# A change to a kernel

A Trainium2 kernel in raw Bass. Each change is traced through the code before it is run; then its result is given, and at the end why.

## The inputs

From the reference program:

~~~python
D_MODEL = 2048
BATCH = 1
SEQ = 256
DEPTH = 1
DEC_BATCH = 1
DEC_SEQ = 64
PAST_LEN = 256
CHUNK = 64
Q_BLOCK = 128
ATT_HEADS = 8
ATT_HD = 64
ATT_WIDTH = ATT_HEADS * 2 * ATT_HD
ROPE_DIM = ATT_HD // 4
ROPE_THETA = 500000.0
SSM_WIDTH = D_MODEL - ATT_WIDTH
SSM_P = 16
SSM_GROUPS = SSM_WIDTH // SSM_P
SSM_N = 64
DT_MIN = 0.001
DT_MAX = 0.1
IN_WIDTH = 3 * ATT_WIDTH + SSM_WIDTH
PEER_HEADS = 8
PEER_KEYS = 128
PEER_EXPERTS = PEER_KEYS * PEER_KEYS
PEER_QDIM = 256
PEER_HALF = PEER_QDIM // 2
PEER_TOPK = 16
PEER_BLOCK = 128
EPS = 1e-6
NEG_INF = -1e30
kernel_name = 'hymba_diffattn_s5_peer_stream_step'
~~~

The reference program's inputs, by name, type and shape:

~~~text
x_prompt: float32 [1, 256, 2048]
x_sample: float32 [1, 64, 2048]
cache_k: float32 [1, 1, 256, 8, 2, 64]
cache_v: float32 [1, 1, 256, 8, 128]
state_ssm_re: float32 [1, 1, 64, 64]
state_ssm_im: float32 [1, 1, 64, 64]
norm1_g: float32 [1, 2048]
w_in: float32 [1, 2048, 4096]
q_norm_g: float32 [1, 64]
k_norm_g: float32 [1, 64]
lambda_q1: float32 [1, 64]
lambda_k1: float32 [1, 64]
lambda_q2: float32 [1, 64]
lambda_k2: float32 [1, 64]
subln_g: float32 [1, 128]
ssm_a_re: float32 [1, 64, 64]
ssm_a_im: float32 [1, 64, 64]
ssm_log_dt: float32 [1, 64]
ssm_b_re: float32 [1, 64, 64, 16]
ssm_b_im: float32 [1, 64, 64, 16]
ssm_c_re: float32 [1, 64, 16, 64]
ssm_c_im: float32 [1, 64, 16, 64]
ssm_d: float32 [1, 1024]
w_glu: float32 [1, 1024, 1024]
b_glu: float32 [1, 1024]
w_out: float32 [1, 2048, 2048]
norm2_g: float32 [1, 2048]
w_peer_q: float32 [1, 2048, 2048]
peer_keys: float32 [1, 8, 2, 128, 128]
peer_u: float32 [1, 16384, 2048]
peer_v: float32 [1, 16384, 2048]
~~~

## The kernel

This version passes the check below. Parts that the changes do not touch are left out, as marked.

~~~python
import math
import numpy as np
import concourse.bass as bass
from concourse import mybir
from contextlib import ExitStack
F32 = mybir.dt.float32
F32R = mybir.dt.float32r
BF16 = mybir.dt.bfloat16
U32 = mybir.dt.uint32
I32 = mybir.dt.int32
ALU = mybir.AluOpType
ACT = mybir.ActivationFunctionType
AX = mybir.AxisListType
P = 128
D = 2048
T_PROMPT, T_SAMPLE = 256, 64
T = T_PROMPT + T_SAMPLE
TILES = [(0, 128), (128, 128), (256, 64)]
NT = len(TILES)
DC = D // P
COLS = 512
BLOCK = 2048
HEADS, HD = 8, 64
PAST = 256
SSM_W, SSM_P, GROUPS, SSM_N = 1024, 16, 64, 64
GP = GROUPS // 2
STEP = 8
CH_PROMPT, CH_SAMPLE = T_PROMPT // STEP, T_SAMPLE // STEP
CH = CH_PROMPT + CH_SAMPLE
# ... lines 30 to 33 left out
SLOTS = 4
SECTIONS = 4
SEC = PK // SECTIONS
TOK = T // SEC
# ... lines 38 to 45 left out
def build(nc, io):
    ctx = ExitStack()
    def sb(name, shape, dt=F32):
        return ctx.enter_context(nc.sbuf_tensor(name, shape, dt))
    def sem(name):
        return ctx.enter_context(nc.semaphore(name))
    with ctx:
        ARENA = 43590
        ring = sb("ring", [P, SLOTS, BLOCK])
        ident = sb("ident", [P, P])
# ... lines 56 to 59 left out
        with ExitStack() as front:
            xT = front.enter_context(nc.sbuf_tensor("xT", [P, DC, T], F32))[:, :, :]
        with ExitStack() as front:
            front.enter_context(nc.sbuf_tensor("arena_before_xn2T", [P, 12288], F32))
            xn2T = front.enter_context(nc.sbuf_tensor("xn2T", [P, DC, T], F32))[:, :, :]
            front.enter_context(nc.sbuf_tensor("arena_before_gates", [P, 23184 - 17408], F32))
# ... lines 66 to 70 left out
        psum = ctx.enter_context(nc.psum_tensor("psum", [P, 8, COLS], F32))
# ... lines 72 to 78 left out
        def at(word, *dims):
            n = math.prod(dims)
            assert word + n <= ARENA, (word, dims)
            r = arena[:, word:word + n]
            if len(dims) == 2:
                return r.rearrange("p (a b) -> p a b", a=dims[0])
            if len(dims) == 3:
                return r.rearrange("p (a b c) -> p a b c", a=dims[0], b=dims[1])
            return r
        def spread(ap, *shape):
            return ap.broadcast_to(list(shape))
# ... lines 90 to 94 left out
        skip = stat(GROUPS)
        lam_in = stat(4, HD)
        ssq, var, rstd = stat(NT), stat(NT), stat(NT)
        nlam = stat(1)
        lam2 = stat(2)
        mx, nb, z, rz = stat(2, 2), stat(2, 2), stat(2, 2), stat(2, 2)
        hs, hv, hr = stat(32), stat(32), stat(32)
        x_tok = at(5120, NT, D)
        proj = at(5120, 4, NT, 1024)
        sq_full = at(17408, D)
        WX = [at(17408, GP, 128), at(21504, GP, 128)]
        tmp_big = at(0, GP, 128)
# ... lines 107 to 111 left out
        bcin = at(25600, 4, 512)
        nci = at(27648, 512)
        AJR, AJI = at(28160, 8, GP), at(28416, 8, GP)
        CA = [at(29696, GP, 128), at(25600, GP, 128)]
        tmp_ca = [at(33792, GP, 128), at(37888, GP, 128)]
        k7 = at(42016, 1024)
        Tm = at(33792, STEP, 1024)
        mask = at(43040, 2, 256)
        dmask = at(43552, 16)
        qkT = at(0, 16, T)
        ckT, cv = at(5120, HEADS, PAST), at(7168, 2, 1024)
        sm = at(9216, 2, 2, T)
        wT = at(10496, 2, 3, 128)
        o_tok = at(11264, NT, 1024)
        sq_head = at(5120, 2048)
# ... lines 127 to 132 stand in the diff
        WTs = at(42016, 2, 512)
        HP = at(0, CH + 2, 2 * GP)
        t1, t2 = at(16896, 2, 64), at(17024, 2, 64)
        HCt = at(2688, 2 * GP, CH)
        Y = at(17408, STEP * 1024)
        y_tok = at(25600, NT, 1024)
        z_tok = at(17408, NT, 1024)
        bglu = at(20480, 1024)
        x2 = at(0, NT, D)
# ... lines 142 to 162 left out
        GM = ex(10240, SEC * T).rearrange("p (i t) -> p i t", i=SEC)
# ... lines 164 to 166 left out
        eqA = [ex(27840 + 160 * i, 160, BF16).rearrange("p (a b) -> p a b", a=TOK) for i in range(2)]
        iT, jT = ex(28160, 160, BF16), ex(28320, 160, BF16)
        gpart = ex(28480, 480, BF16).rearrange("p (a b) -> p a b", a=3)
        x3 = ex(0, NT * D).rearrange("p (a b) -> p a b", a=NT)
        def a_block(s):
            return B_EXP + 2 * SEC * s
        def b_block(s, half):
# ... lines 174 to 180 stand in the diff
            ovar ostd o_ready x_in xs ug_tr ug wt_tr wt f_mm f_out hp hc h_out y_mm y_gl y_save y_in
            yT_tr y_hi y_lo glu_mm glu_b glu_s s_ready mix_tr mix_hi mix_lo x_re out_mm out_x bg
            ssq2 var2 std2 xn2 tr2 xn2T keys x_hi pq_mm qT sc_mm sc_out gmx gex picks pick_tr pickT
            x_lo w_hi w_lo w_used one eq gs_mm gs_out h_g e_w g_lo g_hi e_o e_acc x_sv x_bk fin_tr fin y_out dve act pool rec""".split()
        S = {n: sem(n) for n in names}
        class Chain:
            def __init__(self, eng, name):
                self.eng, self.sem, self.n = eng, S[name], 0
            def add(self, ins):
                self.n += 1
                ins.then_inc(self.sem, 1)
            def wait(self):
                self.eng.wait_ge(self.sem, self.n)
            def __call__(self, ins):
                self.add(ins)
                self.wait()
# ... lines 197 to 207 left out
        def _(sp):
            for n, (t0, r) in enumerate(TILES):
                sp.dma_start(x_tok[0:r, n, :], io["x"][t0:t0 + r, :]).then_inc(S[f"x{n}"], 16)
            def turn(source, first, base, i, free=True):
                for s in range(SLOTS):
                    src = io[source][bass.ds(i * SLOTS + (first + s), 1)].rearrange("o p n -> (o p) n")
                    if free:
                        sp.wait_ge(S["w_lo"], i * (4 * SLOTS) + 4 * (base + s - SLOTS + 1))
                    sp.dma_start(ring[:, s, :], src).then_inc(S[f"slot{s}"], 16)
            turn("w_in", 0, B_IN, 0, free=False)
            with sp.Fori(1, N_IN // SLOTS // 2) as i:
                turn("w_in", 0, B_IN, i)
            sp.wait_ge(S["in_out"], 2 * NT)
            for n, (t0, r) in enumerate(TILES):
                sp.dma_start(io["u_tmp"][t0:t0 + r, :], proj[0:r, 0, n, :]).then_inc(S["u_saved"], 16)
# ... lines 223 to 234 stand in the diff
            sp.dma_start(ckT, io["cache_k"]).then_inc(S["cache"], 16)
            for b in range(2):
                sp.dma_start(cv[:, b, :], io["cache_v"][b * P:(b + 1) * P, :]).then_inc(S["cache"], 16)
            sp.wait_ge(S["pv"], NT * HEADS)
            sp.wait_ge(S["v_out"], 16 * NT)
            sp.dma_start(X[0:CH, :], io["u_tmp"].rearrange("(c i) n -> c (i n)", i=STEP)).then_inc(S["xs"], 16)
            with sp.Fori(0, N_OUT // SLOTS) as i:
                turn("w_out", 0, B_OUT, i)
            turn("w_pq", 0, B_PQ, 0)
            sp.wait_ge(S["out_x"], 12)
            for n, (t0, r) in enumerate(TILES):
                sp.dma_start(io["x_tmp"][t0:t0 + r, :], x2[0:r, n, :]).then_inc(S["x_sv"], 16)
# ... lines 247 to 253 left out
            sp.wait_ge(S["g_lo"], 2 * PK)
            sp.wait_ge(S["x_sv"], 16 * NT)
            for n, (t0, r) in enumerate(TILES):
                sp.dma_start(x3[0:r, n, :], io["x_tmp"][t0:t0 + r, :]).then_inc(S["x_bk"], 16)
            for n, (t0, r) in enumerate(TILES):
                sp.wait_ge(S["fin"], 4 * (n + 1))
                sp.dma_start(io["y"][t0:t0 + r, :], x3[0:r, n, :]).then_inc(S["y_out"], 16)
            sp.wait_ge(S["y_out"], 16 * NT)
        @block.gpsimd
        def _(pool):
            for dst, src in S5IN:
                pool.dma_start(dst, src).then_inc(S["s5in"], 16)
# ... lines 266 to 273 left out
            pool.wait_ge(S["in_out"], 8 * NT)
            pool.dma_start(mask, io["mask"]).then_inc(S["mask"], 16)
            pool.wait_ge(S["s5w"], 1)
            four = (P, GP, STEP, SSM_P)
            def cols(ap):
                return ap.rearrange("p g (j n) -> p g j n", j=STEP)
            def steps(ap):
                return spread(ap.rearrange("p j g -> p g j").unsqueeze(3), *four)
            def chans(ap):
                return spread(ap.rearrange("p (g n) -> p g n", g=GP).unsqueeze(2), *four)
            rr, ri, cre, cim, ncim = steps(AJR), steps(AJI), chans(bcin[:, 2, :]), chans(bcin[:, 3, :]), chans(nci)
            pool.tensor_tensor(cols(CA[0]), rr, cre, ALU.mult).then_inc(S["ca"], 1)
            pool.tensor_tensor(cols(tmp_ca[0]), ri, cim, ALU.mult).then_inc(S["ca"], 1)
            pool.wait_ge(S["ca"], 2)
            pool.tensor_tensor(CA[0], CA[0], tmp_ca[0], ALU.subtract).then_inc(S["ca"], 1)
            pool.tensor_tensor(cols(tmp_ca[1]), ri, cre, ALU.mult).then_inc(S["ca"], 1)
# ... lines 290 to 301 stand in the diff
            pool.wait_ge(S["hp"], 1)
            pool.dma_start(io["states"][:, 0, :], HP[:, CH_PROMPT, :]).then_inc(S["h_out"], 16)
            pool.dma_start(io["states"][:, 1, :], HP[:, CH + 1, :]).then_inc(S["h_out"], 16)
            pool.wait_ge(S["y_gl"], 16)
            pool.dma_start(io["y_tmp"].rearrange("(c i) n -> c (i n)", i=STEP), Y[0:CH, :]).then_inc(S["y_save"], 16)
            pool.wait_ge(S["y_save"], 16)
            for n, (t0, r) in enumerate(TILES):
                pool.dma_start(y_tok[0:r, n, :], io["y_tmp"][t0:t0 + r, :]).then_inc(S["y_in"], 16)
            pool.dma_start(bglu, io["b_glu"].partition_broadcast(P)).then_inc(S["bg"], 16)
            pool.wait_ge(S["h_out"], 32)
            pool.wait_ge(S["y_mm"], 16)
            for n, (t0, r) in enumerate(TILES):
                pool.dma_start(x2[0:r, n, :], io["x"][t0:t0 + r, :]).then_inc(S["x_re"], 16)
            pool.dma_start(keys, io["keys"]).then_inc(S["keys"], 16)
            low_parts(B_GLU, B_EXP + 2 * PK)
        @block.scalar
        def _(act):
            chain = Chain(act, "act")
            for dst, src in CONSTS:
                act.dma_start(dst, src).then_inc(S["consts"], 16)
            for n, (t0, r) in enumerate(TILES):
                act.wait_ge(S[f"x{n}"], 16)
                act.activation(sq_full[0:r, :], x_tok[0:r, n, :], ACT.Square, accum_out=ssq[0:r, n:n + 1]).then_inc(S["ssq"], 1)
                act.wait_ge(S["ssq"], n + 1)
            for n, (t0, r) in enumerate(TILES):
                act.wait_ge(S["var"], n + 1)
                act.activation(var[0:r, n:n + 1], var[0:r, n:n + 1], ACT.Sqrt).then_inc(S["std"], 1)
            def high_rows(src, ready, hi_s):
                for m in range(12):
                    n, j = divmod(m, 4)
                    t0, r = TILES[n]
                    act.wait_ge(S[ready], m + 1)
                    act.activation(x_parts[:, 0, 4 * j:4 * j + 4, t0:t0 + r], src[:, 4 * j:4 * j + 4, t0:t0 + r],
                                   ACT.Copy).then_inc(S[hi_s], 1)
            def high(i, b, turn=SLOTS):
# ... lines 337 to 346 stand in the diff
            act.wait_ge(S["lam_e"], 1)
            act.activation(lam2, lam2, ACT.Exp).then_inc(S["lam"], 1)
            act.wait_ge(S["s5in"], 16 * len(S5IN))
            act.activation(prm[:, 2, :], prm[:, 2, :], ACT.Exp).then_inc(S["s5exp"], 1)
            act.wait_ge(S["s5dt"], 1)
            act.activation(sm_[0], sm_[0], ACT.Exp).then_inc(S["s5exp"], 1)
            act.wait_ge(S["s5dt"], 2)
            act.activation(sm_[1], sm_[1], ACT.Sin).then_inc(S["s5sin"], 1)
            act.activation(sm_[2], sm_[2], ACT.Sin).then_inc(S["s5sin"], 1)
            def evac_in(i, c2):
                for n, (t0, r) in enumerate(TILES):
                    dst = proj[0:r, bass.ds(i, 1), n, c2 * COLS:(c2 + 1) * COLS].rearrange("p o n -> p (o n)")
                    act.wait_ge(S["in_mm"], i * (2 * NT) + (c2 * NT + n + 1))
                    act.activation(dst, psum[0:r, 3 * c2 + n, :], ACT.Copy).then_inc(S["in_out"], 1)
            for b in range(1, 8):
                high(0, b)
# ... lines 363 to 379 stand in the diff
                    act.activation(qkT[:, 4 * j:4 * j + 4, t0:t0 + r],
                                   bank((4 * n + j) % 8).rearrange("p (a b) -> p a b", a=4)[:, :, 0:r], ACT.Copy).then_inc(S["qkT"], 1)
            keys_of = [128, 256, 320]
            def weights_T(u):
                n, h = divmod(u, HEADS)
                r, kk = TILES[n][1], keys_of[n]
                act.wait_ge(S["w_tr"], u + 1)
                if u >= 2:
                    act.wait_ge(S["pv"], u - 1)
                full = kk // P
                src = bank(4 + u % 2).rearrange("p (a b) -> p a b", a=4)
                act.activation(wT[:, u % 2, 0:full, 0:r], src[:, 0:full, 0:r], ACT.Copy).then_inc(S["wT"], 1)
                if kk % P:
                    act.activation(wT[0:64, u % 2, full, 0:r], src[0:64, full, 0:r], ACT.Copy).then_inc(S["wT"], 1)
                else:
                    act.sem_inc(S["wT"], 1)
            for u in range(NT * HEADS):
                n, h = divmod(u, HEADS)
                r, kk = TILES[n][1], keys_of[n]
                for c in range(2):
                    act.wait_ge(S["s_mx"], u + 1)
                    act.activation(sm[0:r, u % 2, c, 0:kk], sm[0:r, u % 2, c, 0:kk], ACT.Exp,
                                   bias=nb[0:r, u % 2, c:c + 1], scale=HD ** -0.5,
                                   accum_out=z[0:r, u % 2, c:c + 1]).then_inc(S["s_exp"], 1)
# ... lines 404 to 412 stand in the diff
            for q in range(16):
                act.wait_ge(S["wt_tr"], q + 1)
# ... lines 415 to 420 stand in the diff
                for g4 in range(4):
                    ins = act.activation(dst[:, 8 * (q // 2) + 2 * g4 + q % 2], psum[0:CH, q % 8, 128 * g4:128 * g4 + 128].rearrange("p (j n) -> p j n", j=STEP),
                                         ACT.Gelu_apprx_tanh)
                ins.then_inc(S["y_gl"], 1)
            high(0, B_GLU)
            for n, (t0, r) in enumerate(TILES):
                for j in range(2):
                    act.wait_ge(S["yT_tr"], 2 * n + j + 1)
                    act.activation(x_parts[:, 0, 4 * j:4 * j + 4, t0:t0 + r],
                                   bank(2 * n + j).rearrange("p (a b) -> p a b", a=4)[:, :, 0:r], ACT.Copy).then_inc(S["y_hi"], 1)
# ... lines 431 to 438 left out
            for n, (t0, r) in enumerate(TILES):
                for j in range(4):
                    act.wait_ge(S["mix_tr"], 4 * n + j + 1)
                    act.activation(x_parts[:, 0, 4 * j:4 * j + 4, t0:t0 + r],
                                   bank((4 * n + j) % 8).rearrange("p (a b) -> p a b", a=4)[:, :, 0:r], ACT.Copy).then_inc(S["mix_hi"], 1)
# ... lines 444 to 449 left out
            for n, (t0, r) in enumerate(TILES):
                act.wait_ge(S["out_x"], 9 + n + 1)
                act.activation(xn2[0:r, n, :], x2[0:r, n, :], ACT.Square, accum_out=ssq[0:r, n:n + 1]).then_inc(S["ssq2"], 1)
                act.wait_ge(S["ssq2"], n + 1)
            for n, (t0, r) in enumerate(TILES):
                act.wait_ge(S["var2"], n + 1)
                act.activation(var[0:r, n:n + 1], var[0:r, n:n + 1], ACT.Sqrt).then_inc(S["std2"], 1)
            high_rows(xn2T, "xn2T", "x_hi")
            def queries_out(c):
                act.wait_ge(S["w_used"], 4 * B_PQ + 16 * (c + 1))
                for k in range(4):
                    act.activation(qT[:, 4 * c + k, :], bank(4 * (c % 2) + k, T), ACT.Copy).then_inc(S["qT"], 1)
            def scores_out(c):
                for n, (t0, r) in enumerate(TILES):
                    act.wait_ge(S["sc_mm"], NT * c + n + 1)
                    act.activation(sc[0:r, n, COLS * c:COLS * (c + 1)], psum[0:r, 4 * (c % 2) + n, :], ACT.Copy).then_inc(S["sc_out"], 1)
# ... lines 466 to 474 left out
            def gelu(s, i, k):
                act.wait_ge(S["w_used"], i * 16 + 4 * (a_block(s) + k + 1))
                act.activation(H[:, bass.ds(i * 4 + k, 1), :].rearrange("p o t -> p (o t)"), bank(k % 2, T),
                               ACT.Gelu_apprx_tanh).then_inc(S["h_g"], 1)
            def gates_out(s, i, k):
                dst = GM[:, :, bass.ds(i * (4 * TOK) + k * TOK, TOK)].rearrange("p i t -> p t i")
                act.wait_ge(S["gs_mm"], i * 4 + (SEC * s + k + 1))
                act.activation(dst, bank(2 + k % 2, TOK * SEC).rearrange("p (t i) -> p t i", t=TOK), ACT.Copy).then_inc(S["gs_out"], 1)
            def gates_out_two(i, k):
                dst = GM[:, :, bass.ds(i * (8 * TOK) + k * TOK, TOK)].rearrange("p i t -> p t i")
                act.wait_ge(S["gs_mm"], i * 8 + (k + 1))
                act.activation(dst, bank(2 + k % 2, TOK * SEC).rearrange("p (t i) -> p t i", t=TOK), ACT.Copy).then_inc(S["gs_out"], 1)
# ... lines 487 to 536 left out
        def _(dve):
            chain = Chain(dve, "dve")
            def tt(out, a, b, op):
                return dve.tensor_tensor(out, a, b, op)
            def var_of(dst, src, n):
                return dve.tensor_scalar(dst, src, 1.0 / n, EPS, ALU.mult, ALU.add)
            def norm_rows(src, dst, ssq_s, var_s, std_s, xn_s):
                for n, (t0, r) in enumerate(TILES):
                    dve.wait_ge(S[ssq_s], n + 1)
                    var_of(var[0:r, n:n + 1], ssq[0:r, n:n + 1], D).then_inc(S[var_s], 1)
                for n, (t0, r) in enumerate(TILES):
                    dve.wait_ge(S[std_s], n + 1)
                    chain(dve.reciprocal(rstd[0:r, n:n + 1], var[0:r, n:n + 1]))
                    dve.tensor_scalar(dst[0:r, n, :], src[0:r, n, :], rstd[0:r, n:n + 1], None, ALU.mult).then_inc(S[xn_s], 1)
            def gain_out(dst, gain, tr_s, out_s):
                for n, (t0, r) in enumerate(TILES):
                    for j in range(4):
                        dve.wait_ge(S[tr_s], 4 * n + j + 1)
                        tt(dst[:, 4 * j:4 * j + 4, t0:t0 + r],
                           bank((4 * n + j) % 8).rearrange("p (a b) -> p a b", a=4)[:, :, 0:r],
                           spread(gain[:, 4 * j:4 * j + 4].unsqueeze(2), P, 4, r), ALU.mult).then_inc(S[out_s], 1)
            norm_rows(x_tok, x_tok, "ssq", "var", "std", "xn")
            dve.wait_ge(S["consts"], ALL_CONSTS)
# ... lines 560 to 571 left out
            dve.tensor_reduce(lam2, lam_in[:, 0:2, :], AX.X, ALU.add).then_inc(S["lam_e"], 1)
# ... lines 573 to 576 left out
            mag, half, full = sm_[0], sm_[1], sm_[2]
# ... lines 578 to 638 left out
            for w, x, y, op in ((WX[0], br, bi, ALU.subtract), (WX[1], bi, br, ALU.add)):
                chain(tt(cols(w), qr, x, ALU.mult))
                chain(tt(cols(tmp_big), qi, y, ALU.mult))
                chain(tt(w, w, tmp_big, op))
            chain(dve.tensor_scalar(nci, bcin[:, 3, :], -1.0, None, ALU.mult))
            a8 = lam_in.rearrange("p a b -> p (a b)")
            a8r, a8n = a8[:, 0:64], a8[:, 64:128]
            chain(dve.tensor_copy(a8r[:, 0:32], AJR[:, 7, :]))
            chain(dve.tensor_copy(a8r[:, 32:64], AJR[:, 7, :]))
# ... lines 648 to 661 stand in the diff
                sq = sq_head[0:r, :].rearrange("p (k h d) -> p k h d", k=2, d=HD)
                heads = (r, 2, 16, HD)
                def per_head(ap):
                    return spread(ap[0:r, :].rearrange("p (k h) -> p k h", k=2).unsqueeze(3), *heads)
                chain(tt(sq, v, v, ALU.mult))
                chain(dve.tensor_reduce(hs[0:r, :], sq_head[0:r, :].rearrange("p (g d) -> p g d", d=HD), AX.X, ALU.add))
                var_of(hv[0:r, :], hs[0:r, :], HD).then_inc(S["hvar"], 1)
                dve.wait_ge(S["hstd"], n + 1)
                chain(dve.reciprocal(hr[0:r, :], hv[0:r, :]))
                chain(tt(v, v, per_head(hr), ALU.mult))
                chain(tt(v, v, spread(qk_g[0:r].unsqueeze(2), *heads), ALU.mult))
                half = (r, 2, 16, 8)
                a, b = v[:, :, :, 0:8], v[:, :, :, 8:16]
                cosr = spread(rope[0:r, n, 0:8].unsqueeze(1).unsqueeze(1), *half)
                sinr = spread(rope[0:r, n, 8:16].unsqueeze(1).unsqueeze(1), *half)
                m = [rt[0:r, k, :].rearrange("p (k h d) -> p k h d", k=2, d=8) for k in range(4)]
                for k, (e, f) in enumerate(((a, cosr), (b, sinr), (b, cosr), (a, sinr))):
                    chain(tt(m[k], e, f, ALU.mult))
                chain(tt(a, m[0], m[1], ALU.subtract))
# ... lines 681 to 709 stand in the diff
                dve.wait_ge(S["pv"], u + 1)
                dve.tensor_copy(o_tok[0:r, n, 128 * h:128 * h + 128], psum[0:r, 6 + u % 2, 0:128]).then_inc(S["o_out"], 1)
# ... lines 712 to 726 stand in the diff
                chain(tt(sq, o, o, ALU.mult))
                chain(dve.tensor_reduce(hs[0:r, 0:HEADS], sq, AX.X, ALU.add))
                var_of(hv[0:r, 0:HEADS], hs[0:r, 0:HEADS], 2 * HD).then_inc(S["ovar"], 1)
                dve.wait_ge(S["ostd"], n + 1)
                chain(dve.reciprocal(hr[0:r, 0:HEADS], hv[0:r, 0:HEADS]))
# ... lines 732 to 743 stand in the diff
                    k = min(12, GP - 12 * b)
                    chain(dve.tensor_copy(FS[:, :, 32 * ri + 12 * b:32 * ri + 12 * b + k].rearrange("p c g -> p g c"),
                                          bank(3 * ri + b, 40 * k).rearrange("p (g c) -> p g c", g=k)))
            dve.sem_inc(S["f_out"], 1)
            chain(dve.memset(HP[:, 0, :], 0.0))
            chain(dve.tensor_copy(HP[:, CH_PROMPT + 1, :], h0))
            def chunk(i, old, new, add, k):
                a8rs, u1, u2 = spread(a8r.unsqueeze(1), P, k, 64), t1[:, 0:k, :], t2[:, 0:k, :]
                tt(u1, old, a8rs, ALU.mult).then_inc(S["rec"], 1)
                tt(u2[:, :, 0:GP], old[:, :, GP:], spread(a8n[:, 0:GP].unsqueeze(1), P, k, GP), ALU.mult).then_inc(S["rec"], 1)
                tt(u2[:, :, GP:], old[:, :, 0:GP], spread(a8n[:, GP:].unsqueeze(1), P, k, GP), ALU.mult).then_inc(S["rec"], 1)
                dve.wait_ge(S["rec"], i * 5 + 3)
                tt(u1, u1, u2, ALU.add).then_inc(S["rec"], 1)
                dve.wait_ge(S["rec"], i * 5 + 4)
                tt(new, u1, add, ALU.add).then_inc(S["rec"], 1)
# ... lines 759 to 765 left out
            dve.sem_inc(S["hp"], 1)
# ... lines 767 to 770 left out
            for c in range(2):
                for n, (t0, r) in enumerate(TILES):
                    dve.wait_ge(S["glu_mm"], 3 * c + n + 1)
                    cc = slice(c * COLS, (c + 1) * COLS)
                    tt(z_tok[0:r, n, cc], psum[0:r, 3 * c + n, :], bglu[0:r, cc], ALU.add).then_inc(S["glu_b"], 1)
# ... lines 776 to 781 left out
            for c in range(4):
                for n, (t0, r) in enumerate(TILES):
                    dve.wait_ge(S["out_mm"], 3 * c + n + 1)
                    xx = x2[0:r, n, c * COLS:(c + 1) * COLS]
                    tt(xx, psum[0:r, 3 * (c % 2) + n, :], xx, ALU.add).then_inc(S["out_x"], 1)
# ... lines 787 to 789 left out
            def top16(rows, values, value_of, index_of, rest_of, count):
                for k in range(count):
                    chain.add(dve.max(value_of(k)[:, 0:8], values(k)))
                chain.wait()
# ... lines 794 to 796 left out
                chain.wait()
                for k in range(count):
                    chain.add(dve.max(value_of(k)[:, 8:16], rest_of(k)))
                chain.wait()
                for k in range(count):
                    chain.add(dve.max_index(index_of(k)[:, 8:16], value_of(k)[:, 8:16], rest_of(k)))
                chain.wait()
# ... lines 804 to 831 left out
            for n, (t0, r) in enumerate(TILES):
# ... lines 833 to 836 left out
                tt(g3, g3, spread(gs[0:r].unsqueeze(2), r, PH, TOPK), ALU.mult).then_inc(S["picks"], 1)
# ... lines 838 to 847 left out
            def one_hots(s, i, k, free=True):
# ... lines 849 to 858 left out
                tt(oneA[k % 2].rearrange("p c (t i) -> p c t i", t=TOK), spread(eqA[k % 2].unsqueeze(1), P, 3, TOK, SEC),
                   spread(gpart[:, :, tok].unsqueeze(3), P, 3, TOK, SEC), ALU.mult).then_inc(S["one"], 1)
            def parts(s, half, i, k, free=True):
# ... lines 862 to 868 left out
                if free:
                    dve.wait_ge(S["w_used"], i * 16 + (4 * b_block(s, half) + 2 * (k - 1)))
# ... lines 871 to 873 left out
            for s in range(SECTIONS):
# ... lines 875 to 886 left out
                for half in range(2):
                    if half == 0:
                        parts(s, 1, 0, 0)
                    for k in range(8):
                        if k % 4 == 3:
                            dve.wait_ge(S["w_used"], 4 * b_block(s, half) + 2 * SEC - 1 + k // 4)
# ... lines 893 to 895 left out
                        if s == 0:
                            dve.tensor_copy(a, bank(k, T)).then_inc(S["e_acc"], 1)
                        else:
                            tt(a, bank(k, T), a, ALU.add).then_inc(S["e_acc"], 1)
# ... lines 900 to 906 left out
            for n, (t0, r) in enumerate(TILES):
                for j in range(4):
                    dve.wait_ge(S["fin_tr"], 4 * n + j + 1)
                    xx = x3[0:r, n, COLS * j:COLS * (j + 1)]
                    tt(xx, psum[0:r, (4 * n + j) % 8, :], xx, ALU.add).then_inc(S["fin"], 1)
        @block.tensor
        def _(pe):
# ... lines 914 to 923 left out
            def dense(i, g0, per_chunk, chunks, mm, out, first=False):
                for c in range(chunks):
                    for dc in range(4 * per_chunk):
# ... lines 927 to 938 left out
                        if not stop:
                            ins.then_inc(S["w_used"], 1)
                        else:
                            pe.wait_ge(S[mm], i * (NT * chunks) + NT * (c + 1))
                            pe.sem_inc(S["w_used"], 1)
            pe.wait_ge(S["consts"], ALL_CONSTS)
            transposes(lambda n, r, dc: x_tok[0:r, n, 128 * dc:128 * (dc + 1)], "xn", "tr1", "xT", 4)
            pe.wait_ge(S["x1_lo"], 12)
# ... lines 947 to 961 stand in the diff
            def scores(u):
                n, h = divmod(u, HEADS)
                (t0, r), kk = TILES[n], keys_of[n]
                if u >= 2:
                    pe.wait_ge(S["s_sm"], u - 1)
                if u == 2 * HEADS:
                    pe.wait_ge(S["cache"], 48)
                for c in range(2):
                    hp = slice(64 * c, 64 * c + 64)
                    q, out = qkT[hp, h, t0:t0 + r], psum[0:r, 2 * (u % 2) + c, :]
                    if n < 2:
                        ins = pe.matmul(out[:, 0:kk], q, qkT[hp, 8 + h, 0:kk], start=True, stop=True)
                    else:
# ... lines 975 to 990 stand in the diff
                for k, w in enumerate(blocks):
                    if n < 2:
                        v = proj[0:w, 3, k, 128 * h:128 * h + 128]
                    else:
                        v = cv[0:w, k, 128 * h:128 * h + 128] if k < 2 else proj[0:w, 3, 2, 128 * h:128 * h + 128]
# ... lines 996 to 1004 stand in the diff
            for k in range(8):
                pe.wait_ge(S["xg"], k + 1)
                for j in range(8):
                    ins = pe.transpose(psum[:, k, CH * j:CH * (j + 1)], Xg[0:CH, k % 2, 128 * j:128 * (j + 1)], ident[0:CH, 0:CH])
                ins.then_inc(S["ug_tr"], 1)
            pe.wait_ge(S["ug"], 8)
# ... lines 1011 to 1016 left out
            def state_inputs(q):
                pe.wait_ge(S["wt"], q + 1)
                for k in range(8):
                    gp, ri, par = 2 * q + k // 4, (k // 2) % 2, k % 2
                    ins = pe.matmul(psum[64 * par:64 * par + 64, 3 * ri + gp // 12, CH * (gp % 12):CH * (gp % 12) + CH],
                                    WTs[:, q % 2, 128 * (2 * (k // 4) + ri) + 64 * par:128 * (2 * (k // 4) + ri) + 64 * par + 64],
                                    UG[:, 2 * gp + par, :], start=True, stop=True)
                ins.then_inc(S["f_mm"], 1)
            for q in range(17):
                if q < 16:
# ... lines 1027 to 1032 stand in the diff
            pe.wait_ge(S["k7st"], 16 * STEP)
            Tg = Tm.rearrange("p j (g n) -> p j g n", g=GROUPS)
            for q in range(16):
                if q >= 8:
                    pe.wait_ge(S["y_gl"], q - 7)
                for k in range(4):
                    g = 8 * (q // 2) + 2 * k + q % 2
                    pr, gp = slice(64 * (g % 2), 64 * (g % 2) + 64), g // 2
                    out = psum[0:CH, q % 8, 128 * k:128 * k + 128]
# ... lines 1042 to 1056 left out
            pe.wait_ge(S["o_ready"], NT)
# ... lines 1058 to 1078 left out
            for c in range(4):
                for b in range(4):
                    if c and b == 1:
                        key_scores(c - 1)
                    for q in range(4):
# ... lines 1084 to 1089 left out
                        ins.then_inc(S["w_used"], 1)
# ... lines 1091 to 1100 left out
            for s in range(SECTIONS):
                def block_in(i, b, free=True):
                    if free:
                        pe.wait_ge(S["h_g"], i * 4 + (SEC * s + b - 1))
                    for q in range(4):
# ... lines 1106 to 1109 left out
                        ins.then_inc(S["w_used"], 1)
# ... lines 1111 to 1139 left out
                for half in range(2):
                    def experts_out(i, first=False, last=False):
                        for k in range(SLOTS):
                            for q in range(4):
# ... lines 1144 to 1155 left out
                                ins.then_inc(S["w_used"], 1)
# ... lines 1157 to 1179 left out
def kernel(**inputs):
# ... lines 1181 to 1188 left out
    for n, (t0, r) in enumerate(TILES):
        rope[:r, n, 0:8] = np.cos(ang[t0:t0 + r])
        rope[:r, n, 8:16] = np.sin(ang[t0:t0 + r])
    mask = np.zeros((P, 2, 256), np.float32)
# ... lines 1193 to 1195 left out
    dmask = np.zeros((P, SSM_P), np.float32)
    dmask[P - SSM_P:] = np.eye(SSM_P)
    skip = np.concatenate([np.zeros((P - SSM_P, GROUPS), np.float32), a["ssm_d"][0].reshape(GROUPS, SSM_P).T])
# ... lines 1199 to 1222 left out
    io = {k: nc.dram_tensor(f"in_{k}", v.shape, F32, kind="ExternalInput").ap() for k, v in arrays.items()}
    outs = {"y": (T, D), "k_all": (T, 1024), "v_all": (T, 1024), "states": (P, 2, 2 * GP)}
    for k, shape in outs.items():
        io[k] = nc.dram_tensor(f"out_{k}", shape, F32, kind="ExternalOutput").ap()
    for k, n in (("u_tmp", 1024), ("y_tmp", 1024), ("x_tmp", D)):
        io[k] = nc.dram_tensor(k, (T, n), F32, kind="Internal").ap()
# ... lines 1229 to 1235 left out
~~~

## The check

Each version is built for the chip and then run in the instruction-level simulator with its race detector on. The run must end, and the outputs must be finite and agree with the reference within bounds. A version can fail by a data race, a semaphore race, a deadlock, NaN or inf, wrong values, a read of memory that it has not written, or a refusal by the build. The simulator fills memory that was never written with NaN and refuses most reads of bytes that still belong to an earlier tile.

## Change 1, to the kernel above

~~~diff
--- before.py
+++ after.py
@@ -127,6 +127,8 @@
         rt = at(7168, 4, 256)
         sq_o = at(42016, 1024)
         X = at(0, STEP * 1024)
+        cre2, nci2 = at(5376, 512), at(5888, 512)
+        dprod = at(6400, GROUPS, SSM_P)
         Xg = at(14336, 2, 1024)
         UG = at(8192, GROUPS, CH)
         FS = at(14336, CH, 2 * GP)
@@ -174,7 +176,7 @@
             return a_block(s) + SEC + half * SEC // 2
         def bank(b, n=COLS):
             return psum[:, b, 0:n]
-        names = """consts x0 x1 x2 ssq var std rst xn tr1 xT x1_hi x1_lo mask ca
+        names = """consts x0 x1 x2 ssq var std rst xn tr1 xT x1_hi x1_lo mask ca c2
             slot0 slot1 slot2 slot3 in_mm in_out u_saved s5in
             lam_e lam s5dt s5exp s5sin s5w k7mm k7out k7st tz v_out k_out
             hvar hstd qk_ready qk_tr qkT  xg cache s_mm s_sm s_mx s_exp w_ready w_tr wT pv o_out
@@ -223,12 +225,12 @@
             with sp.Fori(N_IN // SLOTS // 2, N_IN // SLOTS) as i:
                 turn("w_in", 0, B_IN, i)
             turn("w_glu", 0, B_GLU, 0)
+            sp.wait_ge(S["qk_ready"], NT)
+            for n, (t0, r) in enumerate(TILES):
+                sp.dma_start(io["k_all"][t0:t0 + r, :], proj[0:r, 2, n, :]).then_inc(S["k_out"], 16)
             sp.wait_ge(S["in_out"], 8 * NT)
             for n, (t0, r) in enumerate(TILES):
                 sp.dma_start(io["v_all"][t0:t0 + r, :], proj[0:r, 3, n, :]).then_inc(S["v_out"], 16)
-            sp.wait_ge(S["qk_ready"], NT)
-            for n, (t0, r) in enumerate(TILES):
-                sp.dma_start(io["k_all"][t0:t0 + r, :], proj[0:r, 2, n, :]).then_inc(S["k_out"], 16)
             sp.wait_ge(S["k_out"], 16 * NT)
             sp.wait_ge(S["qkT"], 12)
             sp.wait_ge(S["u_saved"], 16 * NT)
@@ -290,12 +292,17 @@
             pool.wait_ge(S["ca"], 3)
             pool.tensor_tensor(cols(tmp_ca[0]), rr, ncim, ALU.mult).then_inc(S["ca"], 1)
             pool.wait_ge(S["ca"], 5)
-            pool.wait_ge(S["k7mm"], 1)
+            pool.wait_ge(S["xg"], 8)
+            pool.tensor_copy(cre2, bcin[:, 2, :]).then_inc(S["c2"], 1)
+            pool.tensor_copy(nci2, nci).then_inc(S["c2"], 1)
+            pool.tensor_tensor(dprod, spread(skip.unsqueeze(2), P, GROUPS, SSM_P), spread(dmask.unsqueeze(1), P, GROUPS, SSM_P),
+                               ALU.mult).then_inc(S["c2"], 1)
+            pool.wait_ge(S["c2"], 2)
             pool.tensor_tensor(CA[1], tmp_ca[0], tmp_ca[1], ALU.subtract).then_inc(S["ca"], 1)
             pool.wait_ge(S["ca"], 6)
-            pool.wait_ge(S["k7out"], 1)
             pool.memset(Tm, 0.0).then_inc(S["tz"], 1)
             pool.wait_ge(S["tz"], 1)
+            pool.wait_ge(S["k7out"], 2)
             for j in range(STEP):
                 n = SSM_P * (j + 1)
                 pool.dma_start(Tm[0:n, j, :], k7[P - n:P, :]).then_inc(S["k7st"], 16)
@@ -337,10 +344,8 @@
                 k = b % SLOTS
                 act.wait_ge(S[f"slot{k}"], i * (16 * turn // SLOTS) + 16 * (b // SLOTS + 1))
                 for q in range(4):
-                    if b:
+                    if not (isinstance(i, int) and i == b == 0):
                         act.wait_ge(S["w_used"], i * (4 * turn) + (4 * b + q - 3))
-                    elif not isinstance(i, int):
-                        act.wait_ge(S["w_used"], i * (4 * turn) + (q - 3))
                     act.activation(w_parts[:, q, 0, :], ring[:, k, 512 * q:512 * (q + 1)], ACT.Copy).then_inc(S["w_hi"], 1)
             high_rows(xT, "xT", "x1_hi")
             high(0, B_IN)
@@ -363,17 +368,24 @@
                 if b == 4:
                     evac_in(0, 0)
             act.wait_ge(S["s5w"], 1)
-            with act.Fori(1, 4) as i:
+            with act.Fori(1, 3) as i:
                 for b in range(8):
                     high(i, b, 8)
                     if b == 0:
                         evac_in(i - 1, 1)
                     if b == 4:
                         evac_in(i, 0)
+            for b in range(8):
+                high(3, b, 8)
+                if b == 0:
+                    evac_in(2, 1)
+                if b == 4:
+                    evac_in(3, 0)
+                if b in (1, 3, 5):
+                    n, r = b // 2, TILES[b // 2][1]
+                    act.wait_ge(S["hvar"], n + 1)
+                    act.activation(hv[0:r, :], hv[0:r, :], ACT.Sqrt).then_inc(S["hstd"], 1)
             evac_in(3, 1)
-            for n, (t0, r) in enumerate(TILES):
-                act.wait_ge(S["hvar"], n + 1)
-                act.activation(hv[0:r, :], hv[0:r, :], ACT.Sqrt).then_inc(S["hstd"], 1)
             for n, (t0, r) in enumerate(TILES):
                 for j in range(4):
                     act.wait_ge(S["qk_tr"], 4 * n + j + 1)
@@ -404,9 +416,6 @@
                 if u:
                     weights_T(u - 1)
             weights_T(NT * HEADS - 1)
-            for n, (t0, r) in enumerate(TILES):
-                act.wait_ge(S["ovar"], n + 1)
-                act.activation(hv[0:r, 0:HEADS], hv[0:r, 0:HEADS], ACT.Sqrt).then_inc(S["ostd"], 1)
             for k in range(8):
                 act.wait_ge(S["ug_tr"], k + 1)
                 act.activation(UG[:, 8 * k:8 * k + 8, :], bank(k, 320).rearrange("p (a b) -> p a b", a=8), ACT.Copy).then_inc(S["ug"], 1)
@@ -415,6 +424,15 @@
                 if q >= 2:
                     act.wait_ge(S["f_mm"], q - 1)
                 act.activation(WTs[:, q % 2, :], bank(6 + q % 2), ACT.Copy).then_inc(S["wt"], 1)
+                if q in (2, 5, 8):
+                    n, r = q // 3, TILES[q // 3][1]
+                    act.wait_ge(S["ovar"], n + 1)
+                    act.activation(hv[0:r, 0:HEADS], hv[0:r, 0:HEADS], ACT.Sqrt).then_inc(S["ostd"], 1)
+            act.wait_ge(S["o_ready"], NT)
+            for b in range(2):
+                act.wait_ge(S["k7mm"], b + 1)
+                act.activation(k7.rearrange("p (g c n) -> p c g n", c=2, n=SSM_P)[:, b],
+                               bank(6 + b).rearrange("p (g n) -> p g n", g=GP), ACT.Copy).then_inc(S["k7out"], 1)
             for q in range(16):
                 act.wait_ge(S["y_mm"], q + 1)
                 dst = Y[0:CH, :].rearrange("p (j g n) -> p g j n", j=STEP, g=GROUPS)
@@ -648,14 +666,7 @@
             chain(dve.tensor_scalar(a8n[:, 0:32], AJI[:, 7, :], -1.0, None, ALU.mult))
             chain(dve.tensor_copy(a8n[:, 32:64], AJI[:, 7, :]))
             dve.sem_inc(S["s5w"], 1)
-            dprod = tmp_big.rearrange("p a b -> p (a b)")[:, 0:1024].rearrange("p (g n) -> p g n", g=GROUPS)
-            chain(tt(dprod, spread(skip.unsqueeze(2), P, GROUPS, SSM_P), spread(dmask.unsqueeze(1), P, GROUPS, SSM_P), ALU.mult))
-            dve.wait_ge(S["k7mm"], 1)
-            for b in range(2):
-                chain(tt(k7.rearrange("p (g c n) -> p c g n", c=2, n=SSM_P)[:, b], bank(6 + b).rearrange("p (g n) -> p g n", g=GP),
-                         dprod.rearrange("p (g c) n -> p c g n", c=2)[:, b], ALU.add))
-            dve.sem_inc(S["k7out"], 1)
-            dve.wait_ge(S["in_out"], 8 * NT)
+            dve.wait_ge(S["in_out"], 6 * NT)
             dve.wait_ge(S["u_saved"], 16 * NT)
             for n, (t0, r) in enumerate(TILES):
                 v = proj[0:r, 1:3, n, :].rearrange("p k (h d) -> p k h d", d=HD)
@@ -681,29 +692,6 @@
                 chain(tt(b, m[2], m[3], ALU.add))
                 dve.sem_inc(S["qk_ready"], 1)
             keys_of = [128, 256, 320]
-            def scores(u):
-                n, h = divmod(u, HEADS)
-                r, kk, b = TILES[n][1], keys_of[n], u % 2
-                dve.wait_ge(S["s_mm"], u + 1)
-                if u >= 2:
-                    dve.wait_ge(S["w_tr"], u - 1)
-                dst, src = sm[0:r, b, :, 0:kk], psum[0:r, 2 * b:2 * b + 2, 0:kk]
-                if n < 2:
-                    tt(dst, src, spread(mask[0:r, n:n + 1, 0:kk], r, 2, kk), ALU.add).then_inc(S["s_sm"], 1)
-                else:
-                    dve.tensor_copy(dst, src).then_inc(S["s_sm"], 1)
-                dve.wait_ge(S["s_sm"], u + 1)
-                chain(dve.tensor_reduce(mx[0:r, b, :], dst, AX.X, ALU.max))
-                dve.tensor_scalar(nb[0:r, b, :], mx[0:r, b, :], -HD ** -0.5, None, ALU.mult).then_inc(S["s_mx"], 1)
-            def weights(u):
-                n, h = divmod(u, HEADS)
-                r, kk, b = TILES[n][1], keys_of[n], u % 2
-                dve.wait_ge(S["s_exp"], 2 * (u + 1))
-                chain(dve.reciprocal(rz[0:r, b, :], z[0:r, b, :]))
-                chain(tt(rz[0:r, b, 1:2], rz[0:r, b, 1:2], nlam[0:r], ALU.mult))
-                chain(dve.tensor_scalar(sm[0:r, b, 0, 0:kk], sm[0:r, b, 0, 0:kk], rz[0:r, b, 0:1], None, ALU.mult))
-                dve.scalar_tensor_tensor(sm[0:r, b, 0, 0:kk], sm[0:r, b, 1, 0:kk], rz[0:r, b, 1:2], sm[0:r, b, 0, 0:kk],
-                                         ALU.mult, ALU.add).then_inc(S["w_ready"], 1)
             def head_out(u):
                 n, h = divmod(u, HEADS)
                 r = TILES[n][1]
@@ -712,15 +700,46 @@
             dve.wait_ge(S["mask"], 16)
             dve.wait_ge(S["k_out"], 16 * NT)
             units = NT * HEADS
-            for u in range(units + 2):
-                if u < units:
-                    scores(u)
-                if 1 <= u <= units:
-                    weights(u - 1)
-                if u >= 2:
-                    head_out(u - 2)
+            for u in range(units + 3):
+                scores, weights = u < units, 1 <= u <= units
+                if scores:
+                    n = u // HEADS
+                    r, kk, b = TILES[n][1], keys_of[n], u % 2
+                    dst, src = sm[0:r, b, :, 0:kk], psum[0:r, 2 * b:2 * b + 2, 0:kk]
+                    dve.wait_ge(S["s_mm"], u + 1)
+                    if u >= 2:
+                        dve.wait_ge(S["w_tr"], u - 1)
+                    if n < 2:
+                        tt(dst, src, spread(mask[0:r, n:n + 1, 0:kk], r, 2, kk), ALU.add).then_inc(S["s_sm"], 1)
+                    else:
+                        dve.tensor_copy(dst, src).then_inc(S["s_sm"], 1)
+                if u >= 3:
+                    head_out(u - 3)
+                if weights:
+                    wn = (u - 1) // HEADS
+                    wr, wk, wb = TILES[wn][1], keys_of[wn], (u - 1) % 2
+                    e0, e1 = sm[0:wr, wb, 0, 0:wk], sm[0:wr, wb, 1, 0:wk]
+                if scores:
+                    dve.wait_ge(S["s_sm"], u + 1)
+                    chain.add(dve.tensor_reduce(mx[0:r, b, :], dst, AX.X, ALU.max))
+                if weights:
+                    dve.wait_ge(S["s_exp"], 2 * u)
+                    chain.add(dve.reciprocal(rz[0:wr, wb, :], z[0:wr, wb, :]))
+                chain.wait()
+                if scores:
+                    dve.tensor_scalar(nb[0:r, b, :], mx[0:r, b, :], -HD ** -0.5, None, ALU.mult).then_inc(S["s_mx"], 1)
+                if weights:
+                    chain.add(tt(rz[0:wr, wb, 1:2], rz[0:wr, wb, 1:2], nlam[0:wr], ALU.mult))
+                    chain.add(dve.tensor_scalar(e0, e0, rz[0:wr, wb, 0:1], None, ALU.mult))
+                    chain.wait()
+                    dve.scalar_tensor_tensor(e0, e1, rz[0:wr, wb, 1:2], e0, ALU.mult, ALU.add).then_inc(S["w_ready"], 1)
             dve.wait_ge(S["o_out"], units)
-            dve.wait_ge(S["k7st"], 16 * STEP)
+            dve.wait_ge(S["xs"], 16)
+            Xv = X[0:CH, :].rearrange("p (i g n) -> p g i n", i=STEP, g=GROUPS)
+            for k in range(8):
+                if k >= 2:
+                    dve.wait_ge(S["ug_tr"], k - 1)
+                dve.tensor_copy(Xg[0:CH, k % 2, :].rearrange("p (g i n) -> p g i n", g=8, i=STEP), Xv[:, 8 * k:8 * k + 8]).then_inc(S["xg"], 1)
             for n, (t0, r) in enumerate(TILES):
                 o = o_tok[0:r, n, :].rearrange("p (h d) -> p h d", h=HEADS)
                 sq = sq_o[0:r, :].rearrange("p (h d) -> p h d", h=HEADS)
@@ -732,12 +751,6 @@
                 chain(dve.tensor_scalar(hr[0:r, 0:HEADS], hr[0:r, 0:HEADS], 1.0 - LAM_INIT, None, ALU.mult))
                 chain(tt(o, o, spread(hr[0:r, 0:HEADS].unsqueeze(2), r, HEADS, 2 * HD), ALU.mult))
                 tt(o, o, spread(sub_g[0:r].unsqueeze(1), r, HEADS, 2 * HD), ALU.mult).then_inc(S["o_ready"], 1)
-            dve.wait_ge(S["xs"], 16)
-            Xv = X[0:CH, :].rearrange("p (i g n) -> p g i n", i=STEP, g=GROUPS)
-            for k in range(8):
-                if k >= 2:
-                    dve.wait_ge(S["ug_tr"], k - 1)
-                dve.tensor_copy(Xg[0:CH, k % 2, :].rearrange("p (g i n) -> p g i n", g=8, i=STEP), Xv[:, 8 * k:8 * k + 8]).then_inc(S["xg"], 1)
             dve.wait_ge(S["f_mm"], 16)
             for ri in range(2):
                 for b in range(3):
@@ -947,15 +960,7 @@
             dense(0, B_IN, 4, 2, "in_mm", "in_out", first=True)
             with pe.Fori(1, 4) as i:
                 dense(i, B_IN, 4, 2, "in_mm", "in_out")
-            pe.wait_ge(S["s5w"], 1)
-            for g in range(GROUPS):
-                pr, gp = slice(64 * (g % 2), 64 * (g % 2) + 64), g // 2
-                out = psum[:, 6 + g % 2, 16 * gp:16 * gp + 16]
-                pe.matmul(out, WX[0][pr, gp, :], bcin[pr, 2, 16 * gp:16 * gp + 16], start=True, stop=False)
-                ins = pe.matmul(out, WX[1][pr, gp, :], nci[pr, 16 * gp:16 * gp + 16], start=False, stop=True)
-            ins.then_inc(S["k7mm"], 1)
             pe.wait_ge(S["in_out"], 8 * NT)
-            pe.wait_ge(S["k7out"], 1)
             transposes(lambda n, r, hh: proj[0:r, 1 + hh // 8, n, 128 * (hh % 8):128 * (hh % 8) + 128], "qk_ready", "qk_tr", "qkT", 4)
             pe.wait_ge(S["qkT"], 12)
             keys_of = [128, 256, 320]
@@ -975,16 +980,19 @@
                         pe.matmul(out[:, 0:PAST], q, ckT[hp, h, :], start=True, stop=True)
                         ins = pe.matmul(out[:, PAST:kk], q, qkT[hp, 8 + h, t0:t0 + r], start=True, stop=True)
                 ins.then_inc(S["s_mm"], 1)
-            def values(u):
-                n, h = divmod(u, HEADS)
-                (t0, r), kk, b = TILES[n], keys_of[n], u % 2
-                blocks = [min(P, kk - a) for a in range(0, kk, P)]
+            def key_blocks(n):
+                return [min(P, keys_of[n] - a) for a in range(0, keys_of[n], P)]
+            def weights_T(u):
+                n, r, b = u // HEADS, TILES[u // HEADS][1], u % 2
                 pe.wait_ge(S["w_ready"], u + 1)
                 if u >= 2:
                     pe.wait_ge(S["wT"], 2 * (u - 1))
-                for k, w in enumerate(blocks):
+                for k, w in enumerate(key_blocks(n)):
                     ins = pe.transpose(psum[0:w, 4 + b, 128 * k:128 * k + r], sm[0:r, b, 0, 128 * k:128 * k + w], ident[0:r, 0:r])
                 ins.then_inc(S["w_tr"], 1)
+            def values(u):
+                (n, h), b = divmod(u, HEADS), u % 2
+                r, blocks = TILES[n][1], key_blocks(n)
                 pe.wait_ge(S["wT"], 2 * (u + 1))
                 if u >= 2:
                     pe.wait_ge(S["o_out"], u - 1)
@@ -996,9 +1004,13 @@
                     ins = pe.matmul(psum[0:r, 6 + b, 0:128], wT[0:w, b, k, 0:r], v, start=k == 0, stop=k == len(blocks) - 1)
                 ins.then_inc(S["pv"], 1)
             units = NT * HEADS
+            scores(0)
+            scores(1)
             for u in range(units + 1):
                 if u < units:
-                    scores(u)
+                    weights_T(u)
+                if u + 2 < units:
+                    scores(u + 2)
                 if u:
                     values(u - 1)
             pe.wait_ge(S["o_out"], units)
@@ -1027,6 +1039,15 @@
                     state_matrices(q)
                 if q:
                     state_inputs(q - 1)
+            pe.wait_ge(S["c2"], 3)
+            for b in range(2):
+                pe.matmul(bank(6 + b), ident[:, :], dprod.rearrange("p (g c) n -> p c g n", c=2)[:, b], start=True, stop=False)
+                pr = slice(64 * b, 64 * b + 64)
+                for gp in range(GP):
+                    out = psum[:, 6 + b, 16 * gp:16 * gp + 16]
+                    pe.matmul(out, WX[0][pr, gp, :], cre2[pr, 16 * gp:16 * gp + 16], start=False, stop=False)
+                    ins = pe.matmul(out, WX[1][pr, gp, :], nci2[pr, 16 * gp:16 * gp + 16], start=False, stop=True)
+                ins.then_inc(S["k7mm"], 1)
             pe.wait_ge(S["hc"], 2)
             pe.wait_ge(S["ca"], 6)
             pe.wait_ge(S["f_out"], 1)
~~~

### Trace

1. Hunks in order.
- Layout: adds `cre2` at(5376,512), `nci2` at(5888,512), `dprod` at(6400,1024 words).
- Names: semaphore `c2`.
- SP: `k_all` store (`qk_ready`) moves ahead of `v_all` (`in_out`).
- Pool: waits `xg` 8, copies `cre2`/`nci2`, builds `dprod`, then `CA[1]`; `k7out` wait becomes 2, after the memset of `Tm`.
- Act `high`: condition merged.
- Act w_in loop: last turn peeled, with `hvar`/`hstd` at b=1,3,5.
- Act: `ovar`/`ostd` leaves its place before `UG` and enters the `WTs` loop at q=2,5,8; then `k7` evacuation from banks 6,7.
- DVE: `dprod` and `k7` removed; `in_out` wait 8*NT becomes 6*NT; attention loop merged; `Xg` copies move before the output norm; `k7st` wait removed.
- PE: k7 matmuls move after the state loop; attention loop restaged.

2. New buffers. `X` spans 0..8192, so all three lie in it. Pool writes follow `pool.wait_ge(S["xg"], 8)`, when DVE's eight reads of `X` are complete. `HP` is 42*64=2688 words, 0..2688, and `HCt` spans 2688..5248, so neither reaches 5376. `UG` begins at 8192 and `dprod` ends at 7424. `x2` reaches 6144 but its load waits on `y_mm` 16, behind the k7 matmuls. No overlap survives here.

3. `CA[1]` spans 25600..29696, over `bcin`, `nci` and AJR/AJI. Can it destroy inputs still needed? Copies finish under `pool.wait_ge(S["c2"], 2)`; DVE's reads of AJR/AJI precede `s5w`, which Pool has waited for; the pool's own multiplies finish under `ca` 5. PE now reads the copies after `c2` 3, so dprod is complete as well.

4. `high`: i=0,b=0 skips; every other case waits i*4*turn+4*b+q-3. For i=0,b=1,q=0 that is 1; for i=3,b=0,q=0,turn=8 it is 93. Same formula in both old branches.

5. The 6*NT wait. `evac_in` runs u,q,k,v with 2*NT increments each, so 18 covers u, q and k. DVE's scratch is `sq_head` 5120..7168 and `rt` 7168..8192, exactly proj[0] (5120..8192), whose saves are covered by `u_saved` 48. Act: `evac_in(2,1)` at i=3,b=0 supplies increment 18 before the `hvar` wait at b=1. DVE needs no later act step before `hvar` 1, and n=1 needs only `hstd` 1. No cycle. `hv` is read by the chained reciprocal before its next write.

6. Attention cycle test. PE issues scores 0 and 1 first. DVE trip 0: `s_mm` 1, `s_sm` 1, `s_mx` 1. Trip 1: `s_mm` 2, `s_exp` 2, giving `w_ready` 1. PE then does `weights_T(0)` and scores(2), the latter waiting `s_sm` 1. Trip 2 waits `s_mm` 3 and `w_tr` 1, both available. Trip 3 waits `pv` 1 in `head_out(0)`: `values(0)` runs in PE trip 1 after scores(3), and needs `wT` 2, which act's `weights_T(0)` gives after exp(1), needing `s_mx` 2 from DVE trip 1. Middle trip 12: `head_out(9)` needs `pv` 10, from PE trip 10, whose `o_out` wait is 8, met in DVE trip 10. Last trips 24..26: no scores; trip 24 makes `w_ready` 24, trip 26 drains head 23. It advances.

7. Buffers of that loop: `sm[b]` is rewritten for u after `w_tr` u-1, meaning unit u-2 has been transposed. The two chained ops write rz column 1 and e0 with column 0; `chain.wait()` precedes the combining op. Closed.

8. Moved `Xg` copies. They wait `xs` 16, and SP issues that load after `pv` 24 and `v_out`. Xg spans 14336..16384, over the V part of proj, whose reads those same waits cover. Act's `UG` is gated by `ug_tr`. Fine.

9. Now the moved `ostd`. What did its old position order? Previously act waited `ovar` 1..3 before any `UG` or `WTs` write. Addresses: `sq_o = at(42016, 1024)` is 42016..43040; `WTs = at(42016, 2, 512)` is 42016..43040, the same words. `k7 = at(42016, 1024)` also. So the old wait kept DVE's square scratch out of the `WTs` life.

10. Run the new order. Act after `ug` 8: q=0 writes `WTs[0]`; q=1 writes `WTs[1]`; q=2 waits `f_mm` 1, writes `WTs[0]`, and only then waits `ovar` 1. DVE after its eighth `Xg` copy does n=0: `tt(sq, o, o, ALU.mult)` into 42016..43040, with no wait on `wt` or `f_mm`. It then reduces and raises `ovar` 1.

11. Could the unseen body of `state_matrices` order it, by holding `wt_tr` until the norm is done? For n=0 it might. For n=1 it cannot: DVE reaches that square after `dve.wait_ge(S["ostd"], n + 1)` with n=0, and `ostd` 1 comes after act's q=2 write. So the n=1 square overwrites all 128 partitions of both `WTs` slots once q=2 is stored. PE reads `WTs[0]` for q=2 in `state_inputs(2)`, waiting only `wt` 3, and DVE's next `f_mm` wait, 16, is after the whole norm loop. Act writes `WTs[1]` for q=3 after `f_mm` 2 with `ovar` 2 awaited only at q=5. So the DVE write and reduce at n=1 are unordered with the PE read of q=2 and the act write of q=3; the same holds at n=2 around q=5, 6.

12. Could holding PE delay help? A wait on `o_ready` inside the state loop would need `ostd` 3, from q=8, so `WTs` traffic and the squares must interleave. The overlap stands on printed lines.

13. `k7`: act waits `o_ready` 3 and `k7mm`, after all `state_inputs`, so sq_o and `WTs` are dead. PSUM banks 6,7: PE passed `wt` 16 before `state_inputs(15)`, so act has read them. One full-bank K=128 start, then K=64 accumulations into its columns. Pool's `k7out` 2 covers both halves; q=6,7 of the y matmuls follow `k7st`. The printed waits order these accesses between the engines.

14. Weighing: no cycle stops the run before the state loop, and every other move closes. The `sq_o`/`WTs` collision is unordered on every schedule. Wrong values would follow too, but the race detector is expected to meet the unordered SBUF accesses first.

Verdict before the run: it fails with a data race (chance of passing: 4 in 100).

### Result

The version failed with a semaphore race.

~~~text
SemaphoreRace: Activation (I-1401) increments semaphore 149:wT from 3 to 4 and is not ordered after PE (I-8602)'s wait for it >= 2, which can be met by Activation (I-1393) (incremented it to 1) and also by this update: on hardware the wait may pass after either.
~~~

## Why change 1 failed

Another version passed the same check. Against the failing version (the hunks that bear on the fault; 3 others are left out):

~~~diff
--- before.py
+++ after.py
@@ -125,7 +125,7 @@
         o_tok = at(11264, NT, 1024)
         sq_head = at(5120, 2048)
         rt = at(7168, 4, 256)
-        sq_o = at(42016, 1024)
+        sq_o = at(16384, 1024)
         X = at(0, STEP * 1024)
         cre2, nci2 = at(5376, 512), at(5888, 512)
         dprod = at(6400, GROUPS, SSM_P)
@@ -179,7 +179,7 @@
         names = """consts x0 x1 x2 ssq var std rst xn tr1 xT x1_hi x1_lo mask ca c2
             slot0 slot1 slot2 slot3 in_mm in_out u_saved s5in
             lam_e lam s5dt s5exp s5sin s5w k7mm k7out k7st tz v_out k_out
-            hvar hstd qk_ready qk_tr qkT  xg cache s_mm s_sm s_mx s_exp w_ready w_tr wT pv o_out
+            hvar hstd qk_ready qk_tr qkT  xg cache s_mm s_sm s_mx s_exp w_ready w_tr wT wT_part pv o_out
             ovar ostd o_ready x_in xs ug_tr ug wt_tr wt f_mm f_out hp hc h_out y_mm y_gl y_save y_in
             yT_tr y_hi y_lo glu_mm glu_b glu_s s_ready mix_tr mix_hi mix_lo x_re out_mm out_x bg
             ssq2 var2 std2 xn2 tr2 xn2T keys x_hi pq_mm qT sc_mm sc_out gmx gex picks pick_tr pickT
@@ -402,9 +405,7 @@
                 src = bank(4 + u % 2).rearrange("p (a b) -> p a b", a=4)
                 act.activation(wT[:, u % 2, 0:full, 0:r], src[:, 0:full, 0:r], ACT.Copy).then_inc(S["wT"], 1)
                 if kk % P:
-                    act.activation(wT[0:64, u % 2, full, 0:r], src[0:64, full, 0:r], ACT.Copy).then_inc(S["wT"], 1)
-                else:
-                    act.sem_inc(S["wT"], 1)
+                    act.activation(wT[0:64, u % 2, full, 0:r], src[0:64, full, 0:r], ACT.Copy).then_inc(S["wT_part"], 1)
             for u in range(NT * HEADS):
                 n, h = divmod(u, HEADS)
                 r, kk = TILES[n][1], keys_of[n]
@@ -986,14 +986,18 @@
                 n, r, b = u // HEADS, TILES[u // HEADS][1], u % 2
                 pe.wait_ge(S["w_ready"], u + 1)
                 if u >= 2:
-                    pe.wait_ge(S["wT"], 2 * (u - 1))
+                    pe.wait_ge(S["wT"], u - 1)
+                if u >= 2 * HEADS + 2:
+                    pe.wait_ge(S["wT_part"], u - 2 * HEADS - 1)
                 for k, w in enumerate(key_blocks(n)):
                     ins = pe.transpose(psum[0:w, 4 + b, 128 * k:128 * k + r], sm[0:r, b, 0, 128 * k:128 * k + w], ident[0:r, 0:r])
                 ins.then_inc(S["w_tr"], 1)
             def values(u):
                 (n, h), b = divmod(u, HEADS), u % 2
                 r, blocks = TILES[n][1], key_blocks(n)
-                pe.wait_ge(S["wT"], 2 * (u + 1))
+                pe.wait_ge(S["wT"], u + 1)
+                if n == 2:
+                    pe.wait_ge(S["wT_part"], h + 1)
                 if u >= 2:
                     pe.wait_ge(S["o_out"], u - 1)
                 for k, w in enumerate(blocks):
~~~

`weights_T` on the scalar engine raises `wT` twice per unit: once on its copy, once by `act.sem_inc(S["wT"], 1)` when `kk % P` is 0. The PSUM skill page says that sequencer increments wait only for earlier engine instructions to be dispatched, so the bare `sem_inc` does not mark the copy's completion.

PE's `values(0)` waits for `2 * (u + 1)` = 2. By the counts in the message I-1393, the first increment, is unit 0's copy and I-1401, the fourth, is unit 1's `sem_inc`; the message names no source lines, and `weights_T(2)` later waits for 2 as well. The two bare increments, of units 0 and 1, also make 2 without unit 0's copy.

In the passing kernel one `values(u)` raised `w_tr` and then waited on `wT`, so `w_tr` 2, which the scalar engine's unit 1 awaits, came only after PE had passed the wait for 2. The change issues `weights_T(1)` before `values(0)`, and that order is gone.

The repair drops the `sem_inc`: one copy-attached increment per unit on `wT`, and `wT_part` for the 64-row copy, with PE waiting `u + 1` and `h + 1`. This cures the fault.

On a chip the rule permits an early read of `wT`; whether unit 0's copy could be that late is unclear and not run.

The trace in hindsight. Step 6 went wrong. It says `values(0)` "needs `wT` 2, which act's `weights_T(0)` gives", taking the count as proof that unit 0's copy was done. It checked only for a cycle and never asked which increments can make up 2. The printed `act.sem_inc(S["wT"], 1)`, the wait `2 * (u + 1)` and the new PE order `weights_T(u)`, `scores(u + 2)`, `values(u - 1)` show it: in the scalar engine's `weights_T`, unit 1's increments await only `w_tr` 2, which PE now raises before that wait.

Step 7's "Closed" is also too broad: it weighs `sm` and `rz` and leaves out `wT`, the buffer that this wait guards. Step 14's "every other move closes" falls with it, as does its expectation that the SBUF accesses are met first; the attention loop precedes the state loop.

The `sq_o`/`WTs` collision of steps 9 to 12 follows from the printed addresses and waits, but the message does not report it and no run shows it. The passing version does not have it: `sq_o = at(16384, 1024)` ends at 17408, clear of `WTs` at 42016.

To carry over. When a change moves a consumer's wait behind the request that starts the producer's next unit, recount which increments can meet that wait. Count a bare `sem_inc` on the sequencer, with no wait for the engine instruction before it and no explicit drain in between, as no proof that this instruction has finished.
